# A change to a kernel

A Trainium2 kernel in raw Bass. Each change is traced through the code before it is run; then its result is given, and at the end why.

## The inputs

From the reference program:

~~~python
D_MODEL = 1024
BATCH = 1
SEQ = 1024
DEPTH = 1
CHUNK = 64
Q_BLOCK = 128
HEAD_DIM = 64
N_HEADS_FOX = 8
N_HEADS_DSA = 8
IDX_HEADS = 8
IDX_DIM = 64
TOPK_MAX = 256
ROPE_THETA = 10000.0
N_GROUPS = 4
EXPERTS_PER_GROUP = 8
N_EXPERTS = N_GROUPS * EXPERTS_PER_GROUP
TOP_K_INNER = 2
D_EXPERT = 512
EPS = 1e-6
W_FOX = N_HEADS_FOX * HEAD_DIM
W_DSA = N_HEADS_DSA * HEAD_DIM
IN_SPLITS = (W_FOX, W_FOX, W_FOX, N_HEADS_FOX,
             W_DSA, HEAD_DIM, HEAD_DIM,
             IDX_HEADS * IDX_DIM, IDX_DIM, IDX_HEADS,
             D_MODEL, D_MODEL)
IN_COLS = 3 * W_FOX + N_HEADS_FOX + W_DSA + 2 * HEAD_DIM + IDX_HEADS * IDX_DIM + IDX_DIM + IDX_HEADS + 2 * D_MODEL
POOL_WINDOWS = (2, 4, 8, 16)
POOL_GROUPS = len(POOL_WINDOWS)
POOL_WIDTH = D_MODEL // 2
POOL_GROUP_DIM = POOL_WIDTH // POOL_GROUPS
RNN_WIDTH = D_MODEL
RNN_HEADS = 16
RNN_HEAD_DIM = RNN_WIDTH // RNN_HEADS
RNN_CONV = 4
LRU_C = 8.0
D_FF = 3 * D_MODEL
FFN_CONV = 3
PLE_DIM = 256
N_BRANCH = 2
def setup_inputs(seed=0):
    out = dict(first_inputs(seed))
    for name, value in second_inputs(seed + 1).items():
        if name != "x":
            out[name + "_2"] = value
    return out
def setup_inputs(seed=0):
    import zlib
    import numpy as np
    out = dict(_drawn_inputs(seed))
    spreads = {}
    factors = {'norm1_g': 4.293,
     'b_gate': 8.0,
     'qn_fox': 8.0,
     'kn_fox': 8.0,
     'qn_dsa': 8.0,
     'kn_dsa': 8.0,
     'router_b_grp': 33.189,
     'router_b_exp': 30.842,
     'b_rg_gates_2': 21.748,
     'ffn_conv_b_2': 5.176,
     'g_ple_gate_2': 8.0,
     'g_ple_post_2': 3.818,
     'norm2_g': 3.838,
     'g_mix_pre_2': 2.877,
     'g_mix_post_2': 3.319,
     'pool_scale_2': 3.786,
     'g_ffn_post_2': 3.512}
    for name, (base, spread) in spreads.items():
        noise = np.random.default_rng([zlib.crc32(name.encode()), seed]).standard_normal(out[name].shape)
        drawn = base * np.exp(spread * noise) if base else spread * noise
        out[name] = __import__('jax').numpy.asarray(drawn.astype(out[name].dtype))
    for name, factor in factors.items():
        out[name] = (out[name] * factor).astype(out[name].dtype)
    return out
~~~

## The kernel

This version passes the check below. Parts that the changes do not touch are left out, as marked.

~~~python
from contextlib import ExitStack
import numpy as np
import concourse.bass as bass
from concourse import mybir
F32 = mybir.dt.float32
F32R = mybir.dt.float32r
BF16 = mybir.dt.bfloat16
I32 = mybir.dt.int32
ACT = mybir.ActivationFunctionType
ALU = mybir.AluOpType
AX = mybir.AxisListType
ds = bass.ds
P = 128
D = 1024
T = 1024
KD = D // P
NB = T // P
HALF = 512
HD = 64
NH = 8
TOPK = 256
EPS = 1e-6
# ... lines 23 to 26 left out
D_FF = 3072
# ... lines 28 to 49 left out
    def enter(self, i, per):
        self.off, self.start, self.per = i * per, self.n, per
# ... lines 52 to 69 left out
C_FQ, C_FK, C_FV, C_FL, C_DQ, C_DK, C_DV, C_IQ, C_IK, C_IW, C_G = (
# ... lines 71 to 74 left out
N0 = {}
_at = 0
for _name, _n in ITEMS:
    N0[_name] = _at
# ... lines 79 to 83 left out
def program(nc, A, out):
    alloc = nc.alloc_sbuf_tensor_at
    sems, suffix = {}, ""
    def S(name):
        if name not in sems:
            sems[name] = nc.alloc_semaphore(name=name + suffix)
        return sems[name]
# ... lines 91 to 98 left out
    o_ah, o_al = place(32768), place(32768)
    o_b = place(98304)
    o_bh, o_bl, o_c = o_b, o_b + 32768, o_b + 65536
# ... lines 102 to 105 left out
    Ah = alloc("Ah", [P, KD, T], F32R, offset=o_ah)
    Al = alloc("Al", [P, KD, T], F32R, offset=o_al)
    Bh = alloc("Bh", [P, KD, T], F32R, offset=o_bh)
    Bl = alloc("Bl", [P, KD, T], F32R, offset=o_bl)
    C = alloc("C", [P, KD, T], F32, offset=o_c)
    TT = alloc("TT", [P, 4, T], F32, offset=o_t)
    def small(name, shape, dt=F32):
        n = int(np.prod(shape[1:])) * (2 if dt == BF16 else 4)
        return alloc(name, shape, dt, offset=place((n + 31) // 32 * 32))
    ident = small("ident", [P, P])
    identb = small("identb", [P, P], BF16)
    causb = small("causb", [P, P], BF16)
    meanD = small("meanD", [P, P])
# ... lines 119 to 122 left out
    MOD = small("MOD", [P, 48])
# ... lines 124 to 126 left out
    eps = small("eps", [P, 1])
# ... lines 128 to 132 left out
    def vec(name, j=0, n=1):
        return VEC[:, VCOL[name] + j:VCOL[name] + j + n]
    def vecd(name, j):
        return VEC[:, ds(j + VCOL[name], 1)]
# ... lines 137 to 160 left out
    OF = alloc("OF", [P, 4, T], F32, offset=o_al + 16384)
    OD = alloc("OD", [P, 4, T], F32, offset=o_b)
# ... lines 163 to 189 left out
    WTOK = small("WTOK", [P, 2, NB])
# ... lines 191 to 205 left out
    XTl = alloc("XTl", [P, KD, P], F32R, offset=o_ah + 4096)
    SG = alloc("SG", [P, FE], F32, offset=o_ah + 8192)
# ... lines 208 to 219 stand in the diff
    BG = alloc("BG", [P, KD, T], F32, offset=o_bl)
    PR = alloc("PR", [P, NB, 256], F32, offset=o_bl + 16384)
# ... lines 222 to 224 left out
    acc = [nc.alloc_psum_tensor(f"acc{i}", [P, T], F32) for i in range(2)]
    XX = nc.alloc_psum_tensor("XX", [P, T], F32)
    X = [XX[:, i * HALF:(i + 1) * HALF] for i in range(2)]
    Y = nc.alloc_psum_tensor("Y", [P, T], F32)
    dram = lambda name, shape, dt=F32: nc.dram_tensor(name, shape, dt).ap()
# ... lines 230 to 235 left out
    ys = dram("ys", [2 * T, D])
    x2T = dram("x2T", [D, T])
    gates2 = dram("gates2", [2 * D, T])
    x3T = dram("x3T", [D, T])
    x4T = dram("x4T", [D, T])
    tiles = lambda t: t.rearrange("(m p) n -> p m n", p=P)
    w_land = [S("w_land0"), S("w_land1")]
    w_lo, w_used = S("w_lo"), S("w_used")
    acc_free = [S("acc_free0"), S("acc_free1")]
# ... lines 245 to 249 left out
    W2 = A["w_in_2"][0].rearrange("(k p) n -> p k n", p=P)
# ... lines 251 to 253 left out
    WUP = A["w_up_2"][0].rearrange("(k p) n -> p k n", p=P)
    WDN = A["w_down_2"][0].rearrange("(k p) n -> p k n", p=P)
    WPG = A["w_ple_gate_2"][0].rearrange("(k p) n -> p k n", p=P)
    WPP = A["w_ple_proj_2"][0].rearrange("(k p) n -> p k n", p=P)
    landed = {}
# ... lines 259 to 265 left out
    block = stage.enter_context(nc.Block())
    chains = {}
    def chain(e, name):
        if name not in chains:
            chains[name] = Chain(e, S(f"{name}_step"))
        chains[name].e = e
        return chains[name]
    taken = [0, 0]
    def take(r):
        taken[r] += 1
        return taken[r] - 1 or None
    def product_run(pe, n0, n, ih, il, k=KD, k0=0):
# ... lines 278 to 282 left out
    def load(sp, n, r, src, k=KD, m=P, first=False, part=0):
        if not first:
            sp.wait_ge(w_lo, n - 1)
        sp.dma_start(wraw[:, r, 0:k, part:part + m], src).then_inc(w_land[r], 16)
    def load_run(sp, n0, n, src_of, k=KD):
        with sp.Fori(0, n // 2) as i:
            for r in range(2):
                load(sp, n0 + 2 * i + r, r, src_of(2 * i + r), k)
    def split(pool, n, r, land, k=KD, m=P, first=False):
        ch = chain(pool, "pool")
        pool.wait_ge(w_land[r], land)
        if not first:
            pool.wait_ge(w_used, n - 1)
        ch(pool.tensor_tensor(whi[:, r, 0:k, 0:m], wraw[:, r, 0:k, 0:m], one[:, 0:1].unsqueeze(2).broadcast_to([P, k, m]),
                              ALU.mult))
        pool.tensor_tensor(wlo[:, r, 0:k, 0:m], wraw[:, r, 0:k, 0:m], whi[:, r, 0:k, 0:m].bitcast(F32),
                           ALU.subtract).then_inc(w_lo, 1)
    def split_run(pool, n0, n, k=KD):
        ch = chain(pool, "pool")
        with pool.Fori(0, n // 2) as i:
            ch.enter(i, 2)
# ... lines 304 to 314 stand in the diff
                o = acc[r][0:m, h * HALF:(h + 1) * HALF]
                cols = slice(h * HALF, (h + 1) * HALF)
# ... lines 317 to 321 left out
        last.then_inc(w_used, 1)
        if after is not None:
            after(k - 1)
    def ada_load(sp, dst, q, k, landed_sem):
        sp.dma_start(dst, A["ada_w"][0, k * P:(k + 1) * P, q * D:(q + 1) * D]).then_inc(landed_sem, 16)
# ... lines 327 to 339 left out
        ch = chain(pool, "pool")
# ... lines 341 to 348 left out
        ch(pool.affine_select(out=causb[:], in_=causb[:], compare_op=ALU.is_ge, fill=NEG, base=0,
                              pattern=[[-1, P]], channel_multiplier=1))
        ch(pool.affine_select(out=strict[:], in_=strict[:], compare_op=ALU.is_gt, fill=0.0, base=0,
                              pattern=[[1, P]], channel_multiplier=-1))
        pool.sem_inc(S("consts"), 1)
    @block.sync
    def _(sp):
        for b in range(NB):
            sp.dma_start(xrows[:, b, :], A["x"][0, b * P:(b + 1) * P, :]).then_inc(S("x_in"), 16)
        for t, tile in enumerate(VECTORS):
            for name, n in tile:
# ... lines 360 to 363 left out
                else:
                    src = flat(A[name])
# ... lines 366 to 378 left out
    def _(pe):
# ... lines 380 to 385 left out
        for m in range(KD):
            free = take(m % 2)
# ... lines 388 to 393 left out
    def _(act):
        ch = chain(act, "act")
        act.wait_ge(S("vecs"), 1)
        ch(act.activation(cact[:, 0, :], vec("c", 0, 8), ACT.Sigmoid))
        act.sem_inc(S("csig"), 1)
        for m in range(KD):
            act.wait_ge(S("xT_ps"), m + 1)
            ch(act.activation(C[:, m, :], acc[m % 2][:], ACT.Copy))
            act.sem_inc(acc_free[m % 2], 1)
            act.sem_inc(S("xT_done"), 1)
    @block.vector
    def _(dve):
        ch = chain(dve, "dve")
# ... lines 407 to 416 left out
            dve.sem_inc(S("ada_sum"), 1)
        dve.wait_ge(S("ada_cols"), 2)
# ... lines 419 to 472 stand in the diff
            ch = chain(dve, "dve")
            def scale(m):
                ch(dve.scalar_tensor_tensor(src[:, m, :], src[:, m, :], gain(m), rstd, ALU.mult, ALU.mult))
                dve.sem_inc(S(tag + "_scaled"), 1)
            def low(m):
                dve.wait_ge(S(tag + "_hi"), m + 1)
# ... lines 479 to 483 left out
                low_part.then_inc(S(tag + "_lo"), 1)
# ... lines 485 to 503 left out
    mean_square("n1", C, N1T, lambda act, m: act.wait_ge(S("xT_done"), m + 1) if m else act.wait_ge(S("xT_ps"), 8),
                on_pe=True)
    @block.tensor
    def _(pe):
        for q in range(2):
            ada_columns(pe, TT[:, 2 + q, :], X[1][:, (1 - q) * 8:(1 - q) * 8 + 8], q + 1)
# ... lines 510 to 535 left out
    DOTS_FROM = 4
    def dots_after(tile):
        first = max(0, 2 * (KD * tile - DOTS_FROM))
        return first, min(len(dot_pairs), 2 * (KD * (tile + 1) - DOTS_FROM))
    @block.sync
    def _(sp):
# ... lines 542 to 564 left out
        for j, tile in enumerate(Q_TILES):
            c0 = C_DQ + (tile - 8) * P if tile >= 8 else C_FQ + tile * P
            load(sp, Q0 + j, j % 2, W1[:, :, c0:c0 + P])
    @block.gpsimd
    def _(pool):
        for n in range(Q0 + 12):
            split(pool, n, n % 2, landed[n], m=HD + 16 if n == 5 else P, first=n < 2)
# ... lines 572 to 642 left out
        ch = chain(act, "act")
# ... lines 644 to 766 left out
        ch = chain(dve, "dve")
# ... lines 768 to 789 left out
        z, e, l, t, fz, before = (FZ[:, k, :, :] for k in (0, 1, 2, 3, 4, 5))
# ... lines 791 to 969 left out
        ch = chain(dve, "dve")
# ... lines 971 to 1014 left out
        ch = chain(act, "act")
# ... lines 1016 to 1051 left out
    def _(dve):
        ch = chain(dve, "dve")
        for j in range(8):
            dve.wait_ge(S("o_hi"), 8 if j == 4 else j + 1)
            src = OF if j < 4 else OD
            ch(dve.tensor_tensor(Al[:, j, :], src[:, j % 4, :], Ah[:, j, :].bitcast(F32), ALU.subtract))
            dve.sem_inc(S("o_lo"), 1)
# ... lines 1059 to 1080 left out
    def _(pool):
        split_run(pool, N0["proj"], 16, k=4)
        split_run(pool, N0["wout"], 8)
    @block.tensor
    def _(pe):
        pe.wait_ge(S("o_lo"), 8)
        with pe.Fori(0, 8) as m:
            for r in range(2):
                product(pe, 2 * m + N0["proj"] + r, r, Ah, Al, 4, 4 * r, free=m + taken[r])
        taken[0] += 8
        taken[1] += 8
        pe.wait_ge(S("merged"), 8)
        product_run(pe, N0["wout"], 8, Bh, Bl)
    @block.vector
    def _(dve):
        ch = chain(dve, "dve")
# ... lines 1097 to 1119 left out
    def _(act):
        ch = chain(act, "act")
        with act.Fori(0, 4) as i:
            for r in range(2):
                m = 2 * i + r
                act.wait_ge(S("merge_sum"), m + 1)
                act.activation(row(Bh, m), TT[:, 2 * r, :], ACT.Copy).then_inc(S("merge_hi"), 1)
# ... lines 1127 to 1144 left out
    def _(dve):
        ch = chain(dve, "dve")
        dve.wait_ge(S("rt_in"), 16 * 6)
        ch(dve.tensor_copy(rwh[:], rw[:]))
        ch(dve.tensor_tensor(rwl[:], rw[:], rwh[:].bitcast(F32), ALU.subtract))
        dve.sem_inc(S("rt_split"), 1)
# ... lines 1151 to 1154 left out
    def _(sp):
        sp.dma_start(rZ[:], A["no_row"].broadcast_to([SLOTS + 1, P])).then_inc(S("none_in"), 16)
        sp.wait_ge(S("none_in"), 16)
        sp.dma_start(slotlist.rearrange("(s p) a -> s (p a)", p=P), rZ[:]).then_inc(S("none_st"), 16)
        for b in range(NB):
            sp.wait_ge(S("h2_row"), b + 1)
            sp.dma_start(h2rows[b * P:(b + 1) * P, :], hrow[:, b, :]).then_inc(S("h2_st"), 16)
        sp.wait_ge(S("scattered"), 16 * 2 * NB)
        sp.dma_start(rLi[:], slotlist.rearrange("(s p) a -> s (p a)", p=P)).then_inc(S("list_in"), 16)
    @block.gpsimd
    def _(pool):
        pool.wait_ge(S("none_st"), 16)
        pool.wait_ge(S("rt_in"), 16 * 6)
        pool.wait_ge(S("placed"), 1)
        for k in range(2):
            for b in range(NB):
                pool.indirect_dma_start(slotlist, bass.IndirectOffsetOnAxis(ap=POS[:, k, b:b + 1], axis=0),
                                        rTk[:, k, b:b + 1], None).then_inc(S("scattered"), 16)
# ... lines 1173 to 1205 left out
        ch = chain(act, "act")
# ... lines 1207 to 1220 left out
        ch = chain(dve, "dve")
# ... lines 1222 to 1227 left out
        top, first, gap, p2, norm, gw = (rS[:, k, :] for k in range(6))
# ... lines 1229 to 1256 left out
        number, taken_by, after, before = (rNt[:, k, :] for k in range(4))
# ... lines 1258 to 1335 left out
        sp.dma_start(RG[:], tiles(x1T)).then_inc(S("x1T_in"), 16)
# ... lines 1337 to 1419 left out
    def _(act):
# ... lines 1421 to 1428 left out
        def high_up(s, q, first=False):
# ... lines 1430 to 1437 left out
        def result(s):
# ... lines 1439 to 1441 left out
        def slot(s, first=False, last=False):
# ... lines 1443 to 1458 left out
        slot(0, first=True)
        with act.Fori(1, end) as s:
            slot(s)
        slot(end, last=True)
        result(end)
        act.wait_ge(S("ys_free"), n + 1)
        act.sem_inc(S("experts_done"), 1)
    @block.vector
    def _(dve):
# ... lines 1468 to 1491 left out
        def slot(s, first=False, last=False):
# ... lines 1493 to 1498 left out
            if not last:
                dve.wait_ge(S("xs_in"), s * 16 + 32)
                dve.tensor_copy(IDC[:], IDX[:, ds(s + 2, 1)]).then_inc(S("slot_rows"), 1)
# ... lines 1502 to 1506 left out
            dve.tensor_tensor(HTl[:], Y[:, 0:HALF].rearrange("p (m n) -> p m n", m=4), HTh[:].bitcast(F32),
                              ALU.subtract).then_inc(S("h_lo"), 1)
        end = last_slot(dve)
        slot(0, first=True)
        with dve.Fori(1, end) as s:
# ... lines 1512 to 1583 stand in the diff
            product(pe, 2 * j + N0["g2"], 0, Ah, Al, free=j + taken[0])
            pe.wait_ge(S("xc_lo"), j + 1)
# ... lines 1586 to 1600 left out
    def _(act):
        ch = chain(act, "act")
        for g in range(4):
            act.wait_ge(w_used, N0["pool"] + g + 1)
            ch(act.activation(UP[:, g, :], acc[g % 2][:], ACT.Copy))
            act.sem_inc(acc_free[g % 2], 1)
# ... lines 1607 to 1610 left out
        act.sem_inc(S("lru_ln"), 1)
        for r in range(2):
# ... lines 1613 to 1622 stand in the diff
            act.sem_inc(S("xc_hi"), 1)
        def tile(j, last):
# ... lines 1625 to 1629 left out
            for h in range(2):
                (ch if h else ch.count)(act.activation(IN_[:, h * HALF:(h + 1) * HALF], X[h][:], ACT.Sigmoid, bias=vecd("b_rg_gates_2", j + 8)))
# ... lines 1632 to 1638 stand in the diff
            ch(act.activation(IN_, IN_, ACT.Ln, scale=2.0))
            act.sem_inc(S("logs"), 1)
            ch(act.activation(RZ, RZ, ACT.Exp, scale=-1.0))
# ... lines 1642 to 1647 stand in the diff
            ch.enter(j, 11)
# ... lines 1649 to 1665 stand in the diff
    def _(dve):
        ch = chain(dve, "dve")
        lam = vec("lru_lambda_2", 0, 8)
        z, e, l = (sp8[:, k, :] for k in range(3))
        ch(dve.scalar_tensor_tensor(z, lam, -1.0, lam, ALU.mult, ALU.max))
        dve.sem_inc(S("lru_abs"), 1)
# ... lines 1672 to 1677 stand in the diff
                ch(dve.tensor_tensor(TT[:, k, d:], s[:, d:], s[:, 0:T - d], ALU.add))
                s, d, k = TT[:, k, :], 2 * d, 1 - k
            ch(dve.tensor_scalar(s, s, 1.0 / w, None, ALU.mult))
            ch(dve.tensor_tensor(s[:, 0:16], s[:, 0:16], pfix[:, g, :], ALU.mult))
            ch(dve.tensor_tensor(UP[:, g, :], s, UP[:, g, :], ALU.subtract))
# ... lines 1683 to 1694 stand in the diff
        ch(dve.tensor_scalar(z, z, 1e-30, None, ALU.max))
# ... lines 1696 to 1702 left out
        dve.wait_ge(S("bd_in"), 64)
        def low(j):
            weights = bdr[:, :, ds(j, 1), :].rearrange("p g a n -> p g (a n)")
            ch(dve.tensor_copy(bdh[:], weights))
            ch(dve.tensor_tensor(bdl[:], weights, bdh[:].bitcast(F32), ALU.subtract))
            dve.sem_inc(S("bd_split"), 1)
# ... lines 1709 to 1715 stand in the diff
            ch(dve.tensor_tensor(x, x, IN_, ALU.mult))
# ... lines 1717 to 1723 left out
            ch(dve.memset(IN_[:, 0:1], 1.0))
# ... lines 1725 to 1741 stand in the diff
                dve.wait_ge(S("lru_hi"), j + 1)
# ... lines 1743 to 1749 left out
        for g in range(4):
            dve.wait_ge(w_used, N0["poolw"] + g + 1)
            ch(dve.tensor_scalar(TT[:, g % 2, :], acc[g % 2][:], vec("pool_scale_2", g), None, ALU.mult))
            dve.sem_inc(acc_free[g % 2], 1)
# ... lines 1754 to 1781 left out
        sp.dma_start(RG[:], tiles(x2T)).then_inc(S("x2T_in"), 16)
# ... lines 1783 to 1786 left out
        ch = chain(pool, "pool")
# ... lines 1788 to 1808 left out
    def _(dve):
        ch = chain(dve, "dve")
        with dve.Fori(0, 4) as i:
            ch.enter(i, 8)
            for r in range(2):
                m = 2 * i + r
                dve.wait_ge(S(f"gate_in{r}"), i * 32 + 32)
                for g in range(2):
                    dve.wait_ge(w_used, 2 * m + N0["mix"] + g + 1)
                    ch(dve.tensor_tensor(TT[:, 2 * r + g, :], TT[:, 2 * r + g, :], acc[g][:], ALU.mult))
                    dve.sem_inc(acc_free[g], 1)
# ... lines 1820 to 1826 left out
    def _(act):
        ch = chain(act, "act")
        with act.Fori(0, 4) as i:
            for r in range(2):
# ... lines 1831 to 1868 stand in the diff
        @block.gpsimd
        def _(pool):
            split_run(pool, n0, 24)
# ... lines 1872 to 1878 stand in the diff
                product_run(pe, n0, 16, Ah, Al)
            pe.wait_ge(S("hid_lo"), 8 * c + 8)
            product_run(pe, n0 + 16, 8, Bh, Bl)
        @block.vector
# ... lines 1883 to 1912 stand in the diff
                    for r in range(2):
                        m = 2 * i + r
                        dve.wait_ge(w_used, m + n0 + 17)
# ... lines 1916 to 1919 left out
                        dve.sem_inc(acc_free[r], 1)
# ... lines 1921 to 1935 left out
        def _(act):
            ch = chain(act, "act")
            with act.Fori(0, 4) as i:
                ch.enter(i, 2)
                for r in range(2):
# ... lines 1941 to 1945 left out
                    act.activation(row(Bh, j), TT[:, 2 * r, :], ACT.Copy).then_inc(S("hid_hi"), 1)
                ch.leave(4)
    mean_square("n6", C, TT, lambda act, m: act.wait_ge(S("down"), m + 1), summed=KD - 1)
    @block.sync
    def _(sp):
# ... lines 1951 to 1957 stand in the diff
        for k in range(2):
            pe.wait_ge(acc_free[k], take(k))
            for b in range(NB):
                last = pe.transpose(acc[k][:, b * P:(b + 1) * P], PR[:, b, k * P:(k + 1) * P], ident[:])
            last.then_inc(S("p_turned"), 1)
    mean_square("n7", C, TT, lambda act, m: act.wait_ge(S("n6_added"), m + 1), on_pe=True)
    @block.scalar
    def _(act):
        for k in range(2):
            act.wait_ge(S("p_turned"), k + 1)
            act.activation(pTh[:, k, :], acc[k][:], ACT.Copy).then_inc(S("p_hi"), 1)
    @block.vector
    def _(dve):
        ch = chain(dve, "dve")
        for k in range(2):
            dve.wait_ge(S("p_hi"), k + 1)
            ch(dve.tensor_tensor(pTl[:, k, :], acc[k][:], pTh[:, k, :].bitcast(F32), ALU.subtract))
            dve.sem_inc(acc_free[k], 1)
            dve.sem_inc(S("p_lo"), 1)
    normed("n7", C, TT[:, 2, :], lambda m: vec("g_ple_gate_2", m), None, Ah, Al,
# ... lines 1978 to 1984 stand in the diff
        sp.dma_start(RG[:], tiles(x4T)).then_inc(S("x4T_in"), 16)
    @block.gpsimd
    def _(pool):
        split_run(pool, N0["plep"], 8, k=2)
        split_run(pool, N0["pleg"], 8)
    @block.tensor
    def _(pe):
        pe.wait_ge(S("p_lo"), 2)
        product_run(pe, N0["plep"], 8, pTh, pTl, 2)
# ... lines 1994 to 1997 left out
        ch = chain(act, "act")
# ... lines 1999 to 2002 left out
    def _(pe):
        pe.wait_ge(S("n7_lo"), KD)
        product_run(pe, N0["pleg"], 8, Ah, Al)
# ... lines 2006 to 2020 left out
        ch = chain(dve, "dve")
# ... lines 2022 to 2028 left out
        dve.sem_inc(S("result"), 1)
    @block.tensor
    def _(pe):
        pe.wait_ge(S("result"), 1)
        for b in range(NB):
            pe.wait_ge(acc_free[b % 2], take(b % 2))
            for m in range(KD):
                last = pe.transpose(acc[b % 2][:, m * P:(m + 1) * P], C[:, m, b * P:(b + 1) * P], ident[:])
            last.then_inc(S("out_turned"), 1)
    @block.sync
    def _(sp):
        for b in range(NB):
            sp.wait_ge(S("out_row"), b + 1)
            sp.dma_start(out[0, b * P:(b + 1) * P, :], AF[:, b, :]).then_inc(S("out_st"), 16)
        sp.wait_ge(S("out_st"), 16 * NB)
# ... lines 2044 to 2075 left out
~~~

## The check

Each version is built for the chip and then run in the instruction-level simulator with its race detector on. The run must end, and the outputs must be finite and agree with the reference within bounds. A version can fail by a data race, a semaphore race, a deadlock, NaN or inf, wrong values, a read of memory that it has not written, or a refusal by the build. The simulator fills memory that was never written with NaN and refuses most reads of bytes that still belong to an earlier tile.

## Change 1, to the kernel above

~~~diff
--- before.py
+++ after.py
@@ -208,12 +208,13 @@
     Hm = alloc("Hm", [P, FE], F32, offset=o_ah + 10240)
     HTh = alloc("HTh", [P, 4, P], F32R, offset=o_ah + 12288)
     HTl = alloc("HTl", [P, 4, P], F32R, offset=o_ah + 14336)
-    G12 = alloc("G12", [P, NB, 2, D], F32, offset=o_ah)
+    G12 = alloc("G12", [P, 2, NB, D], F32, offset=o_bl)
     RG = alloc("RG", [P, KD, T], F32, offset=o_bh)
     UP = alloc("UP", [P, 4, T], F32, offset=o_bl)
     bdr = alloc("bdr", [P, 2, 8, P], F32, offset=o_bl + 16384)
     bdh = alloc("bdh", [P, 2, P], F32R, offset=o_bl + 24576)
     bdl = alloc("bdl", [P, 2, P], F32R, offset=o_bl + 25600)
+    R3 = alloc("R3", [P, T], F32, offset=o_bl + 28672)
     Bl2 = alloc("Bl2", [P, 4, T], F32R, offset=o_bl + 16384)
     Cl = alloc("Cl", [P, KD, T], F32R, offset=o_c)
     AF = alloc("AF", [P, KD, T], F32, offset=o_ah)
@@ -304,11 +305,13 @@
             for r in range(2):
                 split(pool, n0 + 2 * i + r, r, i * 16 + landed[n0 + r], k)
             ch.leave(n // 2)
-    def product(pe, n, r, ih, il, k=KD, k0=0, m=P, free=None, ready=None, after=None):
+    def product(pe, n, r, ih, il, k=KD, k0=0, m=P, free=None, ready=None, after=None, ahead=None):
         pe.wait_ge(w_lo, n + 1)
         if free is not None:
             pe.wait_ge(acc_free[r], free)
         for j in range(k):
+            if ahead is not None:
+                ahead(j)
             if ready is not None:
                 pe.wait_ge(ready[0], ready[1] + j + 1)
             for h in range(2):
@@ -419,54 +422,62 @@
         ch(dve.tensor_tensor(MOD[:, 0:16], X[1][:, 0:16], vec("ada_b", 0, 16), ALU.add))
         ch(dve.scalar_tensor_tensor(gm[:, 0, :], MOD[:, 8:16], 1.0, vec("norm1_g", 0, 8), ALU.add, ALU.mult))
         dve.sem_inc(S("gm1"), 1)
-    def mean_square(tag, src, tmp, wait, summed=0, on_pe=False, k=0):
+    LN_EXP = "natural_log_exp_and_others"
+    def mean_square(tag, src, tmp, wait, summed=0, on_pe=False):
         @block.scalar
         def _(act):
             ch = chain(act, "act")
+            act.preload_act_table_set(LN_EXP)
             for m in range(KD):
                 wait(act, m)
                 if m >= 2:
-                    act.wait_ge(S(tag + "_sum"), KD * k + m - 1)
+                    act.wait_ge(S(tag + "_sum"), m - 1)
                 ch(act.activation(tmp[:, m % 2, :], src[:, m, :], ACT.Square))
                 act.sem_inc(S(tag + "_sq"), 1)
-            act.wait_ge(S(tag + "_v"), k + 1)
-            ch(act.activation(tmp[:, 2, :], tmp[:, 3, :], ACT.Ln))
-            ch(act.activation(tmp[:, 2, :], tmp[:, 2, :], ACT.Exp, scale=-0.5))
-            act.sem_inc(S(tag + "_root"), 1)
+            root(act, tag, tmp[:, 2, :], (tag + "_sum", KD) if on_pe else (tag + "_mean", 1))
         @block.tensor
         def _(pe):
             if not on_pe:
-                pe.wait_ge(S(tag + "_sum"), KD * k + KD)
+                pe.wait_ge(S(tag + "_sum"), KD)
             for m in range(KD if on_pe else 1):
                 if on_pe:
-                    pe.wait_ge(S(tag + "_sq"), KD * k + m + 1)
-                for h in range(2):
-                    last = pe.matmul(Y[:, h * HALF:(h + 1) * HALF], meanD[:],
-                                     tmp[:, m % 2 if on_pe else 2, h * HALF:(h + 1) * HALF],
-                                     start=(m == 0), stop=(m == KD - 1 or not on_pe))
-                last.then_inc(S(tag + ("_sum" if on_pe else "_mean")), 1)
+                    pe.wait_ge(S(tag + "_sq"), m + 1)
+                add_mean(pe, tmp[:, m % 2 if on_pe else 2, :], m == 0, m == KD - 1 or not on_pe,
+                         tag + ("_sum" if on_pe else "_mean"))
         @block.vector
         def _(dve):
             ch = chain(dve, "dve")
             for m in range(KD if on_pe else summed, KD):
-                dve.wait_ge(S(tag + "_sq"), KD * k + m + 1)
+                dve.wait_ge(S(tag + "_sq"), m + 1)
                 if m == 0:
                     ch(dve.tensor_copy(tmp[:, 2, :], tmp[:, 0, :]))
                 else:
                     ch(dve.tensor_tensor(tmp[:, 2, :], tmp[:, 2, :], tmp[:, m % 2, :], ALU.add))
                 dve.sem_inc(S(tag + "_sum"), 1)
-            if on_pe:
-                dve.wait_ge(S(tag + "_sum"), KD * k + KD)
-            else:
-                dve.wait_ge(S(tag + "_mean"), k + 1)
-            ch(dve.tensor_scalar(tmp[:, 3, :], Y[:], EPS, None, ALU.add))
-            dve.sem_inc(S(tag + "_v"), 1)
-            dve.wait_ge(S(tag + "_root"), k + 1)
-            newton_step(dve, ch, tmp[:, 2, :], tmp[:, 3, :])
-    def newton_step(dve, ch, r, v):
-        ch(dve.scalar_tensor_tensor(Y[:], r, -0.5, r, ALU.mult, ALU.mult))
-        ch(dve.tensor_tensor(Y[:], Y[:], v, ALU.mult))
-        ch(dve.scalar_tensor_tensor(r, Y[:], 1.5, r, ALU.add, ALU.mult))
+            newton_step(dve, ch, tag, tmp[:, 2, :], tmp[:, 3, :])
+    def add_mean(pe, squares, first, last, done):
+        for h in range(2):
+            ins = pe.matmul(Y[:, h * HALF:(h + 1) * HALF], meanD[:], squares[:, h * HALF:(h + 1) * HALF],
+                            start=first, stop=last)
+        ins.then_inc(S(done), 1)
+    def root(act, tag, r, mean_done):
+        ch = chain(act, "act")
+        act.wait_ge(S(mean_done[0]), mean_done[1])
+        ch(act.activation(r, Y[:], ACT.Ln, bias=eps[:]))
+        ch(act.activation(r, r, ACT.Exp, scale=-0.5))
+        act.sem_inc(S(tag + "_root"), 1)
+    def newton_step(dve, ch, tag, r, t):
+        dve.wait_ge(S(tag + "_root"), 1)
+        ch(dve.scalar_tensor_tensor(t, r, -0.5, r, ALU.mult, ALU.mult))
+        ch(dve.scalar_tensor_tensor(t, Y[:], EPS, t, ALU.add, ALU.mult))
+        ch(dve.scalar_tensor_tensor(r, t, 1.5, r, ALU.add, ALU.mult))
+    def split_rows(tag, m, act=None, dve=None, gain=None):
+        if act is not None:
+            act.activation(Ah[:, m, :], C[:, m, :], ACT.Copy, scale=gain(m)).then_inc(S(tag + "_hi"), 1)
+        if dve is not None:
+            dve.wait_ge(S(tag + "_hi"), m + 1)
+            dve.scalar_tensor_tensor(Al[:, m, :], C[:, m, :], gain(m), Ah[:, m, :].bitcast(F32), ALU.mult, ALU.subtract)\
+               .then_inc(S(tag + "_lo"), 1)
     def normed(tag, src, rstd, gain, shift, dh, dl, wait, keep=False):
         @block.vector
         def _(dve):
@@ -1512,72 +1523,98 @@
             slot(s)
         slot(end, last=True)
         place(end)
-    @block.sync
-    def _(sp):
-        sp.wait_ge(S("experts_done"), 1)
-        for b in range(NB):
-            sp.dma_start(G12[:, b, :, :], ys[2 * b * P:2 * (b + 1) * P, :].rearrange("(p k) n -> p k n", k=2))\
-              .then_inc(S(f"y_in{b % 2}"), 16)
-        for m in range(KD):
-            sp.wait_ge(S("x2_done"), m + 1)
-            sp.dma_start(x2T[m * P:(m + 1) * P, :], C[:, m, :]).then_inc(S("x2T_st"), 16)
-    @block.tensor
-    def _(pe):
-        pe.wait_ge(S("y_sum"), NB)
-        for m in range(KD):
-            pe.wait_ge(acc_free[m % 2], take(m % 2))
-            for b in range(NB):
-                last = pe.transpose(acc[m % 2][:, b * P:(b + 1) * P], G12[:, b, 0, m * P:(m + 1) * P], ident[:])
-            last.then_inc(S("y_turned"), 1)
-    @block.vector
-    def _(dve):
-        ch = chain(dve, "dve")
-        for b in range(NB):
-            dve.wait_ge(S(f"y_in{b % 2}"), 16 * NB // 2)
-            ch(dve.tensor_scalar(G12[:, b, 0, :], G12[:, b, 0, :], WTOK[:, 0, b:b + 1], None, ALU.mult))
-            ch(dve.scalar_tensor_tensor(G12[:, b, 0, :], G12[:, b, 1, :], WTOK[:, 1, b:b + 1], G12[:, b, 0, :],
-                                        ALU.mult, ALU.add))
-            dve.sem_inc(S("y_sum"), 1)
-        dve.wait_ge(S("x1T_in"), 16)
-        for m in range(KD):
-            dve.wait_ge(S("y_turned"), m + 1)
-            ch(dve.scalar_tensor_tensor(C[:, m, :], acc[m % 2][:], MOD[:, 40 + m:41 + m], RG[:, m, :],
-                                        ALU.mult, ALU.add))
-            dve.sem_inc(acc_free[m % 2], 1)
-            dve.sem_inc(S("x2_done"), 1)
-    mean_square("n2", C, TT, lambda act, m: act.wait_ge(S("x2_done"), m + 1), on_pe=True, k=1)
     stage.close()
-    lasting = [n for n in sems if n.startswith(("w_", "acc_free")) or n in ("x2T_st", "act_step", "dve_step", "pool_step")]
+    lasting = [n for n in sems if n.startswith(("w_", "acc_free")) or n in ("x1T_in", "act_step", "dve_step", "pool_step")]
     nc.clear_and_free_semaphores([sems[n] for n in sems if n not in lasting])
     nc.all_engine_barrier()
     sems, suffix = {n: sems[n] for n in lasting}, "_b2"
     stage = ExitStack()
     block = stage.enter_context(nc.Block())
-    normed("n3", C, TT[:, 2, :], lambda m: vec("g_mix_pre_2", m), None, Ah, Al,
-           lambda dve: dve.wait_ge(S("x2T_st"), 16 * KD))
+    turn_banks = (acc[1], XX)
+    gain3 = lambda m: vec("g_mix_pre_2", m)
     @block.sync
     def _(sp):
+        for b in range(NB):
+            sp.dma_start(G12[:, :, b, :], ys[2 * b * P:2 * (b + 1) * P, :].rearrange("(p k) n -> p k n", k=2))\
+              .then_inc(S(f"y_in{b}"), 16)
+        in2 = lambda c0: lambda j: W2[:, :, ds(j * P + c0, P)]
+        for j in range(4):
+            load(sp, N0["pool"] + j, j % 2, W2[:, :, j * P:(j + 1) * P])
+        for m in range(KD):
+            sp.wait_ge(S("x2_done"), m + 1)
+            sp.dma_start(x2T[m * P:(m + 1) * P, :], C[:, m, :]).then_inc(S("x2T_st"), 16)
         sp.dma_start(pfix[:].rearrange("p g n -> p (g n)"), A["pool_fix"].broadcast_to([P, 64])).then_inc(S("fix_in"), 16)
-        for name, n, c0 in (("pool", 4, 0), ("rx", 8, 512), ("g2", 16, 2560), ("rg", 8, 1536)):
-            load_run(sp, N0[name], n, lambda j, c0=c0: W2[:, :, ds(j * P + c0, P)])
-            if name == "pool":
-                sp.wait_ge(S("bd_zero"), 1)
-                for g in range(2):
-                    for h in range(2):
-                        sp.dma_start(bdr[h * HD:(h + 1) * HD, g, :, h * HD:(h + 1) * HD],
-                                     A["w_rg_gates_2"][0, g].rearrange("(j h) i o -> h i j o", h=2)[h])\
-                          .then_inc(S("bd_in"), 16)
+        sp.wait_ge(S("bd_zero"), 1)
+        for g in range(2):
+            for h in range(2):
+                sp.dma_start(bdr[h * HD:(h + 1) * HD, g, :, h * HD:(h + 1) * HD],
+                             A["w_rg_gates_2"][0, g].rearrange("(j h) i o -> h i j o", h=2)[h])\
+                  .then_inc(S("bd_in"), 16)
+        load_run(sp, N0["rx"], 8, in2(512))
+        load_run(sp, N0["g2"], 16, in2(2560))
+        load_run(sp, N0["rg"], 8, in2(1536))
     @block.gpsimd
     def _(pool):
         ch = chain(pool, "pool")
-        ch(pool.memset(bdr[:], 0.0))
-        pool.sem_inc(S("bd_zero"), 1)
-        for name, n in (("pool", 4), ("rx", 8), ("g2", 16), ("rg", 8)):
+        for j in range(4):
+            split(pool, N0["pool"] + j, j % 2, landed[N0["pool"] + j])
+            if j == 1:
+                pool.wait_ge(S("y_turned"), KD)
+                ch(pool.memset(bdr[:], 0.0))
+                pool.sem_inc(S("bd_zero"), 1)
+        for name, n in (("rx", 8), ("g2", 16), ("rg", 8)):
             split_run(pool, N0[name], n)
+    @block.tensor
+    def _(pe):
+        def turn(m):
+            if m >= 2:
+                pe.wait_ge(S("x2_done"), m - 1)
+            for b in range(NB):
+                last = pe.transpose(turn_banks[m % 2][:, b * P:(b + 1) * P], G12[:, 0, b, m * P:(m + 1) * P], ident[:])
+            last.then_inc(S("y_turned"), 1)
+        def ahead(j):
+            if j + 2 < KD:
+                turn(j + 2)
+        def after(j):
+            pe.wait_ge(S("n3_sq"), j + 1)
+            add_mean(pe, TT[:, j % 2, :], j == 0, j == KD - 1, "n3_sum")
+        pe.wait_ge(S("y_sum"), NB)
+        turn(0)
+        turn(1)
+        product(pe, N0["pool"], 0, Ah, Al, free=take(0), ready=(S("n3_lo"), 0), ahead=ahead, after=after)
+    @block.scalar
+    def _(act):
+        ch = chain(act, "act")
+        act.preload_act_table_set(LN_EXP)
+        for m in range(KD):
+            act.wait_ge(S("x2_done"), m + 1)
+            split_rows("n3", m, act=act, gain=gain3)
+            if m >= 2:
+                act.wait_ge(S("n3_sum"), m - 1)
+            act.activation(TT[:, m % 2, :], C[:, m, :], ACT.Square).then_inc(S("n3_sq"), 1)
+        root(act, "n3", R3[:], ("n3_sum", KD))
+    @block.vector
+    def _(dve):
+        ch = chain(dve, "dve")
+        for b in range(NB):
+            dve.wait_ge(S(f"y_in{b}"), 16)
+            ch(dve.tensor_scalar(G12[:, 0, b, :], G12[:, 0, b, :], WTOK[:, 0, b:b + 1], None, ALU.mult))
+            ch(dve.scalar_tensor_tensor(G12[:, 0, b, :], G12[:, 1, b, :], WTOK[:, 1, b:b + 1], G12[:, 0, b, :],
+                                        ALU.mult, ALU.add))
+            dve.sem_inc(S("y_sum"), 1)
+        dve.wait_ge(S("x1T_in"), 16)
+        for m in range(KD + 1):
+            if m < KD:
+                dve.wait_ge(S("y_turned"), m + 1)
+                ch(dve.scalar_tensor_tensor(C[:, m, :], turn_banks[m % 2][:], MOD[:, 40 + m:41 + m], RG[:, m, :],
+                                            ALU.mult, ALU.add))
+                dve.sem_inc(S("x2_done"), 1)
+            if m:
+                split_rows("n3", m - 1, dve=dve, gain=gain3)
+        newton_step(dve, ch, "n3", R3[:], TT[:, 3, :])
     RZ, IN_, LG = RG[:, 2, :], RG[:, 3, :], RG[:, 4, :]
     @block.tensor
     def _(pe):
-        product(pe, N0["pool"], 0, Ah, Al, free=take(0), ready=(S("n3_lo"), 0))
         product(pe, N0["pool"] + 1, 1, Ah, Al, free=take(1))
         product_run(pe, N0["pool"] + 2, 10, Ah, Al)
         with pe.Fori(0, 8) as j:
@@ -1613,10 +1650,8 @@
             act.sem_inc(S(f"gates2_st{r}"), 16)
         act.sem_inc(S("ri"), 1)
         def gate_tile(j, r):
-            act.wait_ge(w_used, 2 * j + N0["g2"] + r + 1)
-            act.wait_ge(S(f"gates2_st{r}"), j * 16 + 16)
-            ch(act.activation(TT[:, 2 + r, :], acc[r][:], ACT.Sigmoid))
-            act.sem_inc(acc_free[r], 1)
+            act.wait_ge(S("gate_raw"), 2 * j + r + 1)
+            ch(act.activation(TT[:, 2 + r, :], TT[:, 2 + r, :], ACT.Sigmoid))
             act.dma_start(gates2[ds(j * 2 * P + r * P, P), :], TT[:, 2 + r, :]).then_inc(S(f"gates2_st{r}"), 16)
         def high(j):
             ch(act.activation(Bh[:, 0, :], row(C, j), ACT.Copy))
@@ -1632,7 +1667,6 @@
             act.sem_inc(S("ri"), 1)
             if not last:
                 high(j + 1)
-            gate_tile(j, 1)
             act.wait_ge(S("z"), j + 1)
             ch(act.activation(IN_, RZ, ACT.Tanh))
             ch(act.activation(LG, IN_, ACT.Ln, bias=1.0))
@@ -1642,6 +1676,7 @@
             act.wait_ge(S("log_diff"), j + 1)
             ch(act.activation(IN_, IN_, ACT.Exp, scale=0.5))
             act.sem_inc(S("mult"), 1)
+            gate_tile(j, 1)
         act.wait_ge(S("xc"), 1)
         high(0)
         with act.Fori(0, 7) as j:
@@ -1649,17 +1684,12 @@
             tile(j, False)
             ch.leave(7)
         tile(7, True)
-        act.sem_inc(S("lru_out"), 2)
-        for j in range(KD + 1):
-            if j < KD:
-                act.wait_ge(w_used, N0["rg"] + j + 1)
-                act.wait_ge(S("lru_out"), j + 1)
-                ch(act.activation(TT[:, j % 2, :], acc[j % 2][:], ACT.Gelu_apprx_tanh))
-                act.sem_inc(acc_free[j % 2], 1)
-                act.sem_inc(S("rg_out"), 1)
-            if j:
-                act.wait_ge(S("lru_out"), j + 2)
-                act.activation(Bh[:, j - 1, :], C[:, j - 1, :], ACT.Copy).then_inc(S("lru_hi"), 1)
+        for j in range(KD):
+            act.wait_ge(S("rg_raw"), j + 1)
+            ch(act.activation(TT[:, j % 2, :], TT[:, j % 2, :], ACT.Gelu_apprx_tanh))
+            act.sem_inc(S("rg_out"), 1)
+            act.wait_ge(S("lru_out"), j + 1)
+            act.activation(Bh[:, j, :], C[:, j, :], ACT.Copy).then_inc(S("lru_hi"), 1)
         for g in range(4):
             act.activation(Ah[:, g, :], UP[:, g, :], ACT.Copy).then_inc(S("d_hi"), 1)
     @block.vector
@@ -1672,6 +1702,7 @@
         dve.wait_ge(S("fix_in"), 16)
         for g, w in enumerate(POOL_WINDOWS):
             dve.wait_ge(S("u_out"), g + 1)
+            ch(dve.tensor_tensor(UP[:, g, :], UP[:, g, :], R3[:], ALU.mult))
             s, d, k = UP[:, g, :], 1, 0
             while d < w:
                 ch(dve.tensor_copy(TT[:, k, 0:d], s[:, 0:d]))
@@ -1683,12 +1714,13 @@
             for j in range(2 * g, 2 * g + 2):
                 r = j % 2
                 dve.wait_ge(w_used, N0["rx"] + j + 1)
-                x = C[:, j, :]
-                ch(dve.tensor_scalar(x, acc[r][:], vec("conv_w_2", j + 24), vec("conv_b_2", j), ALU.mult, ALU.add))
+                x, u = C[:, j, :], TT[:, 2 + r, :]
+                ch(dve.tensor_tensor(u, acc[r][:], R3[:], ALU.mult))
+                dve.sem_inc(acc_free[r], 1)
+                ch(dve.tensor_scalar(x, u, vec("conv_w_2", j + 24), vec("conv_b_2", j), ALU.mult, ALU.add))
                 for back in range(1, 4):
-                    ch(dve.scalar_tensor_tensor(x[:, back:], acc[r][:, 0:T - back], vec("conv_w_2", j + 8 * (3 - back)),
+                    ch(dve.scalar_tensor_tensor(x[:, back:], u[:, 0:T - back], vec("conv_w_2", j + 8 * (3 - back)),
                                                 x[:, back:], ALU.mult, ALU.add))
-                dve.sem_inc(acc_free[r], 1)
         dve.sem_inc(S("xc"), 1)
         dve.wait_ge(S("lru_ln"), 1)
         ch(dve.tensor_scalar(z, e, 1.0, 1.0, ALU.add, ALU.subtract))
@@ -1709,7 +1741,14 @@
             dve.wait_ge(S("xc_hi"), j + 1)
             ch(dve.tensor_tensor(Bh[:, 1, :], row(C, j), Bh[:, 0, :].bitcast(F32), ALU.subtract))
             dve.sem_inc(S("xc_lo"), 1)
+        def gate_raw(j, r):
+            dve.wait_ge(w_used, 2 * j + N0["g2"] + r + 1)
+            dve.wait_ge(S(f"gates2_st{r}"), j * 16 + 16)
+            ch(dve.tensor_tensor(TT[:, 2 + r, :], acc[r][:], R3[:], ALU.mult))
+            dve.sem_inc(acc_free[r], 1)
+            dve.sem_inc(S("gate_raw"), 1)
         def tile(j, last):
+            gate_raw(j, 0)
             dve.wait_ge(S("ri"), j + 2)
             x = row(C, j)
             ch(dve.tensor_scalar(RZ, RZ, sp8[:, 0, ds(j, 1)], None, ALU.mult))
@@ -1725,17 +1764,22 @@
             ch(dve.tensor_tensor(IN_, IN_, x, ALU.mult))
             ch(dve.tensor_tensor_scan(x, RZ, IN_, 0.0, ALU.mult, ALU.add))
             dve.sem_inc(S("lru"), 1)
+            gate_raw(j, 1)
         dve.sem_inc(S("lru"), 1)
         low(0)
         with dve.Fori(0, 7) as j:
-            ch.enter(j, 9)
+            ch.enter(j, 11)
             tile(j, False)
             ch.leave(7)
         tile(7, True)
         with dve.Fori(0, 4) as i:
-            ch.enter(i, 4)
+            ch.enter(i, 6)
             for r in range(2):
                 j = 2 * i + r
+                dve.wait_ge(w_used, j + N0["rg"] + 1)
+                ch(dve.tensor_tensor(TT[:, r, :], acc[r][:], R3[:], ALU.mult))
+                dve.sem_inc(acc_free[r], 1)
+                dve.sem_inc(S("rg_raw"), 1)
                 dve.wait_ge(S("rg_out"), j + 1)
                 ch(dve.tensor_tensor(row(C, j), row(C, j), TT[:, r, :], ALU.mult))
                 dve.sem_inc(S("lru_out"), 1)
@@ -1831,38 +1875,59 @@
                 m = 2 * i + r
                 act.wait_ge(S("merge_sum"), m + 1)
                 act.activation(row(Ah, m), TT[:, 2 * r, :], ACT.Copy).then_inc(S("merge_hi"), 1)
-    def after_product(tag, n0, gain, residual_in, stored, result):
+    def after_product(tag, n0, gain, residual_in, stored, result, *split):
         def copied(act, m):
             act.wait_ge(w_used, n0 + m + 1)
             ch = chain(act, "act")
             ch(act.activation(C[:, m, :], acc[m % 2][:], ACT.Copy))
             act.sem_inc(acc_free[m % 2], 1)
         mean_square(tag, C, TT, copied)
-        finish(tag, gain, residual_in, stored, result)
-    def finish(tag, gain, residual_in, stored, result):
+        finish(tag, gain, residual_in, stored, result, *split)
+    def finish(tag, gain, residual_in, stored, result, next_weights, split_as=None, split_gain=None):
         @block.vector
         def _(dve):
             ch = chain(dve, "dve")
             dve.wait_ge(S(residual_in), 16)
-            for m in range(KD):
-                ch(dve.scalar_tensor_tensor(C[:, m, :], C[:, m, :], vec(gain, m), TT[:, 2, :], ALU.mult, ALU.mult))
-                ch(dve.tensor_tensor(C[:, m, :], C[:, m, :], RG[:, m, :], ALU.add))
-                dve.sem_inc(S(tag + "_added"), 1)
+            for m in range(KD + 1):
+                if m < KD:
+                    ch(dve.scalar_tensor_tensor(C[:, m, :], C[:, m, :], vec(gain, m), TT[:, 2, :], ALU.mult, ALU.mult))
+                    ch(dve.tensor_tensor(C[:, m, :], C[:, m, :], RG[:, m, :], ALU.add))
+                    dve.sem_inc(S(tag + "_added"), 1)
+                if m and split_as:
+                    split_rows(split_as, m - 1, dve=dve, gain=split_gain)
         @block.sync
         def _(sp):
+            next_weights(sp)
             for m in range(KD):
                 sp.wait_ge(S(tag + "_added"), m + 1)
                 sp.dma_start(result[m * P:(m + 1) * P, :], C[:, m, :]).then_inc(S(stored), 16)
-    after_product("n4", N0["wo"], "g_mix_post_2", "x2T_in", "x3T_st", x3T)
-    mean_square("n5", C, TT, lambda act, m: act.wait_ge(S("n4_added"), m + 1), on_pe=True)
-    normed("n5", C, TT[:, 2, :], lambda m: vec("g_ffn_pre_2", m), None, Ah, Al,
-           lambda dve: dve.wait_ge(S("x3T_st"), 16 * KD))
+    def first_up(sp):
+        for r in range(2):
+            load(sp, N0["ffn0"] + r, r, WUP[:, :, r * D_FF:r * D_FF + P])
+    after_product("n4", N0["wo"], "g_mix_post_2", "x2T_in", "x3T_st", x3T, first_up, "n5", lambda m: vec("g_ffn_pre_2", m))
+    gain5 = lambda m: vec("g_ffn_pre_2", m)
+    R5 = TT[:, 3, :]
+    @block.scalar
+    def _(act):
+        for m in range(KD):
+            act.wait_ge(S("n4_added"), m + 1)
+            split_rows("n5", m, act=act, gain=gain5)
+            if m >= 2:
+                act.wait_ge(S("n5_sum"), m - 1)
+            act.activation(TT[:, m % 2, :], C[:, m, :], ACT.Square).then_inc(S("n5_sq"), 1)
+        root(act, "n5", R5, ("n5_sum", KD))
+    @block.tensor
+    def _(pe):
+        def after(j):
+            pe.wait_ge(S("n5_sq"), j + 1)
+            add_mean(pe, TT[:, j % 2, :], j == 0, j == KD - 1, "n5_sum")
+        product(pe, N0["ffn0"], 0, Ah, Al, free=take(0), ready=(S("n5_lo"), 0), after=after)
     CH = D_FF // D
     for c in range(CH):
         n0 = N0[f"ffn{c}"]
         @block.sync
         def _(sp):
-            with sp.Fori(0, 8) as j:
+            with sp.Fori(0 if c else 1, 8) as j:
                 for r in range(2):
                     load(sp, n0 + 2 * j + r, r, WUP[:, :, ds(j * P + (c * D + r * D_FF), P)])
             load_run(sp, n0 + 16, 8, lambda m: WDN[:, c * KD:(c + 1) * KD, ds(m * P, P)])
@@ -1872,7 +1937,6 @@
         @block.tensor
         def _(pe):
             if c == 0:
-                product(pe, n0, 0, Ah, Al, free=take(0), ready=(S("n5_lo"), 0))
                 product(pe, n0 + 1, 1, Ah, Al, free=take(1))
                 product_run(pe, n0 + 2, 14, Ah, Al)
             else:
@@ -1883,30 +1947,34 @@
         def _(dve):
             ch = chain(dve, "dve")
             if c == 0:
-                dve.wait_ge(S("n5_lo"), KD)
+                newton_step(dve, ch, "n5", R5, TT[:, 2, :])
             with dve.Fori(0, 4) as i:
-                ch.enter(i, 10)
+                ch.enter(i, 14)
                 for r in range(2):
                     j = 2 * i + r
-                    g = TT[:, 2 * r, :]
+                    g, u = TT[:, 2 * r, :], TT[:, 1, :]
                     dve.wait_ge(w_used, 2 * j + n0 + 1)
-                    ch(dve.tensor_scalar(g, acc[0][:], vecd("ffn_conv_w_2", j + 8 * c + 48), vecd("ffn_conv_b_2", j + 8 * c),
+                    ch(dve.tensor_tensor(u, acc[0][:], R5, ALU.mult))
+                    dve.sem_inc(acc_free[0], 1)
+                    ch(dve.tensor_scalar(g, u, vecd("ffn_conv_w_2", j + 8 * c + 48), vecd("ffn_conv_b_2", j + 8 * c),
                                          ALU.mult, ALU.add))
                     for back in range(1, 3):
-                        ch(dve.scalar_tensor_tensor(g[:, back:], acc[0][:, 0:T - back],
+                        ch(dve.scalar_tensor_tensor(g[:, back:], u[:, 0:T - back],
                                                     vecd("ffn_conv_w_2", j + 8 * c + 24 * (2 - back)), g[:, back:],
                                                     ALU.mult, ALU.add))
-                    dve.sem_inc(acc_free[0], 1)
                     dve.sem_inc(S("conv"), 1)
                     dve.wait_ge(w_used, 2 * j + n0 + 2)
+                    ch(dve.tensor_tensor(u, acc[1][:], R5, ALU.mult))
+                    dve.sem_inc(acc_free[1], 1)
                     dve.wait_ge(S("gelu"), j + 8 * c + 1)
-                    ch(dve.tensor_tensor(g, g, acc[1][:], ALU.mult))
-                    dve.sem_inc(acc_free[1], 1)
+                    ch(dve.tensor_tensor(g, g, u, ALU.mult))
                     dve.sem_inc(S("hid"), 1)
                     dve.wait_ge(S("hid_hi"), j + 8 * c + 1)
                     ch(dve.tensor_tensor(row(Bl, j), g, row(Bh, j).bitcast(F32), ALU.subtract))
                     dve.sem_inc(S("hid_lo"), 1)
                 ch.leave(4)
+            if c == 0:
+                dve.wait_ge(S("x3T_st"), 16 * KD)
             if c < CH - 1:
                 with dve.Fori(0, 4) as i:
                     ch.enter(i, 2)
@@ -1951,7 +2019,10 @@
         sp.wait_ge(w_used, N0["ffn2"] + 24)
         sp.dma_start(RG[:], tiles(x3T)).then_inc(S("x3T_in"), 16)
         sp.dma_start(PR[:], A["p_2"][0, 0].rearrange("(b p) n -> p b n", p=P)).then_inc(S("p_in"), 16)
-    finish("n6", "g_ffn_post_2", "x3T_in", "x4T_st", x4T)
+    def first_plep(sp):
+        for r in range(2):
+            load(sp, N0["plep"] + r, r, WPP[:, :, r * P:(r + 1) * P], k=2)
+    finish("n6", "g_ffn_post_2", "x3T_in", "x4T_st", x4T, first_plep)
     @block.tensor
     def _(pe):
         pe.wait_ge(S("p_in"), 16)
@@ -1978,7 +2049,7 @@
            lambda dve: dve.wait_ge(S("x4T_st"), 16 * KD))
     @block.sync
     def _(sp):
-        load_run(sp, N0["plep"], 8, lambda m: WPP[:, :, ds(m * P, P)], k=2)
+        load_run(sp, N0["plep"] + 2, 6, lambda m: WPP[:, :, ds(m * P + 2 * P, P)], k=2)
         load_run(sp, N0["pleg"], 8, lambda m: WPG[:, :, ds(m * P, P)])
         sp.wait_ge(S("n6_added"), KD)
         sp.wait_ge(S("x4T_st"), 16 * KD)
~~~

### Trace

1. Hunks in order.
 - G12 moves from o_ah to o_bl as [P,2,NB,D]; R3 is new at o_bl+28672.
 - product gains `ahead`.
 - mean_square loses `k` and the `_v` step; Ln now reads Y with `bias=eps[:]`. add_mean, root and split_rows are new, and newton_step is rewritten.
 - The combine of expert rows moves from the first block to the second; `lasting` swaps x2T_st for x1T_in.
 - n3 is fused: unnormalised C*gain goes into Ah/Al, and R3 is applied after the products (pool, rx, g2, rg).
 - Gate sigmoids read TT after a DVE scale (`gate_raw`); the tail uses `rg_raw`.
 - finish takes next_weights and an optional split; n5 is fused with R5 = TT[:,3,:]; FFN uses u = TT[:,1,:]; the first plep loads move earlier.

2. Space of G12: 2*8*1024*4 = 65536 bytes at o_bl = o_b+32768, so it spans o_b+32768 to o_b+98304, covering Bl and all of C (o_c = o_b+65536). Bl is 8*1024*4 = 32768 bytes, so k=0 covers Bl and k=1 covers C exactly. The end matches o_b's 98304, so nothing is out of bounds.

3. Does writing C[:, m] overwrite G12 k=1 before it is read? The DVE reads `G12[:, 1, b, :]` in the first loop, all b, then writes C in the second, same queue, each op through ch. The load into C's bytes follows the stage close and the barrier. RG sits at o_bh and is loaded from x1T in the first block; G12 starts at o_bl, past RG's 32768 bytes. This holds.

4. Does G12 k=0 collide with UP, bdr, R3, all in Bl? UP (o_bl, 16384 bytes) is written by ACT after `act.wait_ge(w_used, N0["pool"] + g + 1)`, which follows every turn, since the last turn m=7 is issued at j=5 of product "pool" 0. bdr (o_bl+16384, 8192 bytes) is memset after `pool.wait_ge(S("y_turned"), KD)`. R3 is written by root after n3_sum = 8, raised by the PE after the turns, in order on that engine. These close on PE in-order completion.

5. ys rows: the loads previously waited on `experts_done`. Now there is no wait, but the block close and `nc.all_engine_barrier()` precede them. ACT waits `ys_free` >= n+1 before `act.sem_inc(S("experts_done"), 1)`, and ACT passes that wait before reaching the barrier, so the stores have landed. Clearing the semaphore experts_done has no reader now, yet the increment precedes the clear: ACT makes it before the block close.

6. x1T_in is lasting: its load is issued in the first block, and the DVE waits `x1T_in` 16 in the second. It is not cleared, so the wait remains valid. x2T_st is no longer lasting; it is created in block 2 and counts 16 per tile from zero. The later load `sp.dma_start(RG[:], tiles(x2T))` has omitted lines above it.

7. Turn and PSUM. turn(0) uses acc[1], turn(1) XX. turn(m) for m>=2 waits x2_done >= m-1, so tile m-2 has been read from that bank. Product 0 uses acc[0] after `take(0)`. Does turn(0) wait on acc_free[1]? It does not. The last user of acc[1] precedes the barrier, so its reads have finished. Previously `take` in the combine added 4 to each parity, with 4 matching increments; both are removed, so the counts stay paired. Then product pool+1 on acc[1] uses `free=take(1)`, which holds from old increments. Is the last x2_done read of acc[1] ordered? m=6 is read from acc[1] before x2_done 7. Product 0 at j=7 waits n3_lo 8, which the DVE raises after all of it. The order is closed.

8. Do the interleaved turns break accumulation? Transposes go to acc[1] and XX, add_mean to Y, the product to acc[0]: separate 4 KiB two-bank tensors, so flags do not clear each other.

9. Deadlock trace for n3. DVE m=0: y_turned 1, C[0], x2_done 1. m=1: y_turned 2, x2_done 2, then split_rows 0 waits n3_hi 1; ACT gives it after x2_done 1. PE j=0: turn(2) waits x2_done 1, then n3_lo 1; after(0) waits n3_sq 1. ACT m=2: n3_hi, waits n3_sum 1, from after(0).
 DVE m=2 needs y_turned 3, given by turn(2). PE j=1: turn(3) waits x2_done 2. Last: DVE m=7 needs turn(7) at j=5, which needs x2_done 6 and earlier n3_lo 5; by then DVE has done m=6 with split 5. DVE m=8 does split 7. No cycle.
 When does product call `after`? The printed tail shows `after(k - 1)`; the lines before it are omitted. If after(j-1) is called late, after(0) runs during j=1 following n3_lo 2, which needs n3_hi 2 and C[2] from turn(2); ACT m=1 needs no sum. ACT m=2 issues n3_hi 3 before waiting for n3_sum 1. At j=7, n3_lo 8 needs n3_hi 8, which comes after ACT's m=7 hi, preceded by m=6's wait n3_sum 5, given by after(4) at j=5. This also ends.

10. Weights. sync loads pool+0..3 with `wait_ge(w_lo, n-1)`; Pool splits 0, 1, then waits y_turned 8, then splits 2, 3. SP's load of pool+2 needs w_lo for pool+0, satisfied early; pool+3 needs pool+1. The x2T stores follow, then bd_zero. PE product 0 needs w_lo pool+1 only. Pool's wait y_turned 8 is met inside product 0. Split j=2 waits w_used after product 0, and SP does not block it. No cycle. `pool.memset` is followed by split's chained op, and bdr has no other user until bd_zero.

11. Do bdr loads and the scratch of g2 conflict with R3? bdl ends at 25600+2*128*4 = 26624, and R3 spans 28672 to 32768, within Bl. Bl2 at o_bl+16384 is [P,4,T] = 16384 bytes, spanning 16384 to 32768, so it overlaps R3. Bl2's write is in left-out DVE lines after the rg loop, and R3's last reader is that DVE loop in `ch.enter(i, 6)`. The pool-branch lows for UP follow d_hi, placed after ACT's eight rows, which need lru_out 8, later than the last R3 read.

12. R3's readers: DVE alone, after newton_step on the same chained queue. newton_step's t is TT[:,3,:], then reused as u only afterwards. In newton_step Y is read while the PE has finished n3_sum 8. Next Y writer: omitted or n4, far later.

13. ACT's `act.activation(TT[:, m % 2, :], ...)` reuses TT[m%2] after n3_sum m-1, read by the PE. The TT at block start has no outstanding user behind the barrier. DVE's pooling writes TT[0], TT[1] after u_out, which follows product 0's add_means.

14. Conv: u = TT[:,2+r,:]. Are TT[2..3] otherwise in use? gate_raw writes them only after xc. acc_free[r] is raised after u is formed, before C is written; the PE then may refill acc, which u no longer needs.

15. gate_raw: DVE waits gates2_st r >= 16j+16; ACT seeds with 16, so j=0 passes and j=1 needs the first store landed. ACT now needs gate_raw 2j+r+1. DVE tile j: gate_raw(j,0) at top, then waits ri j+2; ACT's tile in omitted lines runs gate_tile(j,0) somewhere before ri. DVE raises gate_raw 2j+1 first. gate_raw(j,1) comes last on DVE and gate_tile(j,1) last on ACT, after mult. The DVE wait for w_used g2+2j+2 needs PE: product g2 with r=1, in omitted lines, after X products from xc_lo j+1.16. Conv overwrites C while the x2T store reads it: is that ordered? The removed `normed("n3", ...)` carried `dve.wait_ge(S("x2T_st"), 16 * KD)` on the DVE. In the new code SP issues `sp.dma_start(x2T[...], C[:, m, :]).then_inc(S("x2T_st"), 16)`, and the DVE later runs `ch(dve.tensor_scalar(x, u, ...))` with `x = C[:, j, :]`. DVE waits between: y_turned, n3_hi, n3_root, fix_in, u_out, w_used rx+j+1. The pooling lines up to the conv are all printed, and none waits on x2T_st. ACT and PE waits behind u_out and w_used (n3_lo, acc_free, w_lo) do not include it either.

17. Could fix_in or the rx load's landing stand in, being later on SP's queue? The Trainium skill's DMA page says completion is not FIFO per issuing engine and names the completion semaphore as the ordering available. It also says a later descriptor completing on one queue of one SDMA engine means an earlier one has finished reading; rx loads and stores both span 128 partitions, so on silicon the read may well be over. That is a per-engine property, not a wait; whether the detector credits it is not settled. By semaphores the store's read of C and the conv's write are unordered.

18. Compare n5: finish stores C to x3T, and the down loop's write to C is guarded by the new `dve.wait_ge(S("x3T_st"), 16 * KD)`. The n3 side has no counterpart.

19. FFN counts: per r seven chained ops (u, scalar, two backs, u, mult, subtract), so 14; the rg loop adds one per r, so 6; the LRU loop adds two, so 11. R5 in TT[3] survives, since g uses TT[0], TT[2] and u TT[1]. `Fori(0 if c else 1, 8)` resumes after first_up, and plep resumes at +2.

20. Weighing: deadlock, aliasing and chain counts close. The one open place is C: eight x2T stores against the rx conv writes, with the only x2T_st guard on the DVE removed. Values should be unaffected by timing, so the forecast is a race report on C.

Verdict before the run: it fails with a data race (chance of passing: 29 in 100).

### Result

The version passed the check. It also gave the right result on a Trainium2 chip.

## Why change 1 passed

A near version deadlocked:

~~~text
DeadlockException: Deadlock detected!
simulate(): machine quiescent with 42 timeline(s) still parked — deadlock:
  core 0 I-12681: parked on SemWait { wait: SyncWait { sync_type: semaphore, id: 103, ant_name: Some("w_used"), wait_mode: sem_ge_reg, wait_value: None, wait_reg: Some("Pool_tmp_12678") }, receive_overhead_ns: 35 }
  core 0 I-13352: parked on SemWait { wait: SyncWait { sync_type: semaphore, id: 105, ant_name: Some("acc_free1"), wait_mode: sem_ge_reg, wait_value: None, wait_reg: Some("PE_tmp_13297") }, receive_overhead_ns: 29 }
~~~

From that version to this one (the hunks that bear on the fault; 2 others are left out):

~~~diff
--- before.py
+++ after.py
@@ -1685,13 +1685,10 @@
             ch.leave(7)
         tile(7, True)
-        act.sem_inc(S("lru_out"), 2)
-        for j in range(KD + 1):
-            if j < KD:
-                act.wait_ge(S("rg_raw"), j + 1)
-                ch(act.activation(TT[:, j % 2, :], TT[:, j % 2, :], ACT.Gelu_apprx_tanh))
-                act.sem_inc(S("rg_out"), 1)
-            if j:
-                act.wait_ge(S("lru_out"), j + 2)
-                act.activation(Bh[:, j - 1, :], C[:, j - 1, :], ACT.Copy).then_inc(S("lru_hi"), 1)
+        for j in range(KD):
+            act.wait_ge(S("rg_raw"), j + 1)
+            ch(act.activation(TT[:, j % 2, :], TT[:, j % 2, :], ACT.Gelu_apprx_tanh))
+            act.sem_inc(S("rg_out"), 1)
+            act.wait_ge(S("lru_out"), j + 1)
+            act.activation(Bh[:, j, :], C[:, j, :], ACT.Copy).then_inc(S("lru_hi"), 1)
         for g in range(4):
             act.activation(Ah[:, g, :], UP[:, g, :], ACT.Copy).then_inc(S("d_hi"), 1)
@@ -1887,5 +1884,5 @@
         mean_square(tag, C, TT, copied)
         finish(tag, gain, residual_in, stored, result, *split)
-    def finish(tag, gain, residual_in, stored, result, split_as=None, split_gain=None):
+    def finish(tag, gain, residual_in, stored, result, next_weights, split_as=None, split_gain=None):
         @block.vector
         def _(dve):
@@ -1901,8 +1898,12 @@
         @block.sync
         def _(sp):
+            next_weights(sp)
             for m in range(KD):
                 sp.wait_ge(S(tag + "_added"), m + 1)
                 sp.dma_start(result[m * P:(m + 1) * P, :], C[:, m, :]).then_inc(S(stored), 16)
-    after_product("n4", N0["wo"], "g_mix_post_2", "x2T_in", "x3T_st", x3T, "n5", lambda m: vec("g_ffn_pre_2", m))
+    def first_up(sp):
+        for r in range(2):
+            load(sp, N0["ffn0"] + r, r, WUP[:, :, r * D_FF:r * D_FF + P])
+    after_product("n4", N0["wo"], "g_mix_post_2", "x2T_in", "x3T_st", x3T, first_up, "n5", lambda m: vec("g_ffn_pre_2", m))
     gain5 = lambda m: vec("g_ffn_pre_2", m)
     R5 = TT[:, 3, :]
@@ -1927,5 +1928,5 @@
         @block.sync
         def _(sp):
-            with sp.Fori(0, 8) as j:
+            with sp.Fori(0 if c else 1, 8) as j:
                 for r in range(2):
                     load(sp, n0 + 2 * j + r, r, WUP[:, :, ds(j * P + (c * D + r * D_FF), P)])
~~~

The tightest place is the rg tail. For each j the DVE raises `rg_raw`, waits `rg_out`, multiplies, raises `lru_out`, then stops at `dve.wait_ge(S("lru_hi"), j + 1)`. ACT must therefore give `lru_hi` 1 without needing `rg_raw` 2. The new loop does: after Gelu j it waits `act.wait_ge(S("lru_out"), j + 1)` and copies `Bh[:, j, :]`.

In the near version ACT waited `rg_raw` 2 before copying row 0, while the DVE, held at `lru_hi` 1, could not raise it. rg tile 1 stays in acc[1], so the PE most likely parks at rg+3, the next user of acc[1] (`acc_free1`), and Pool behind it on `w_used`. The message names the semaphores, not the tiles.

The near version also held a second cycle at n5 (not run). ACT stops at m=2 for `n5_sum` 1, the DVE at `n5_hi` 4 with `n4_added` at 5, and SP at `n4_added` 6, ahead of the ffn0 weights the PE needs. `next_weights(sp)` before the stores prevents it.

The rule comes from the code: an increment that an engine waits for must not sit behind another engine's wait that only the first engine's later lines can end.

The trace in hindsight. Step 16 (run into 15) rightly found that no printed DVE line before the conv waits `x2T_st`. Step 17 went wrong in concluding from it that the x2T store's read of C and the conv's write are unordered, and step 20's race forecast rested on that. Step 17 had the answer and set it aside as "a per-engine property, not a wait". The rx loads follow the stores on SP's queue. Both have 128 partitions on each side, so k = 16 by the DMA page, which says a later completion means earlier reads are finished. `w_land`, `w_lo` and `w_used` carry that to the conv. Likely the detector credits this; its rule is not printed. A read guarantee suffices for write-after-read.

Step 20 said deadlock closes, yet the rg tail and n5 were not traced for it. The rg tail got only a count in step 19, and n5 only "resumes after first_up". The printed `lru_hi`, `rg_raw` and `next_weights(sp)` lines would have shown both closures.

To carry over. When the read of a PSUM result moves from one engine to another, run the new handshake for j=0 and j=1 against every later wait on both engines, and check that weights are issued before stores that depend on their product. For a write after a DMA's read, check whether a later completed DMA on the same queue and the same k engines already orders it.
